# A change to a kernel

A Trainium2 kernel in raw Bass. Each change is traced through the code before it is run; then its result is given, and at the end why.

## The inputs

From the reference program:

~~~python
D_MODEL = 1024
BATCH = 1
SEQ = 256
DEPTH = 2
N_A = DEPTH // 2
N_B = DEPTH - N_A
Q_BLOCK = 128
RMS_EPS = 1e-6
FOX_HEADS = 16
FOX_HEAD_DIM = D_MODEL // FOX_HEADS
FOX_WIDTH = FOX_HEADS * FOX_HEAD_DIM
MLA_HEADS = 16
MLA_NOPE = 64
MLA_ROPE = 32
MLA_V = 64
KV_RANK = 4 * MLA_V
Q_RANK = 12 * MLA_V
ROPE_THETA = 10000.0
D_FF = ((8 * D_MODEL // 3 + 255) // 256) * 256
DEPTH_2 = 1
CHUNK = 64
N_MEM = 256
EPS = 1e-6
SB_HEADS = 8
SB_HEAD_DIM = 64
SB_WIDTH = SB_HEADS * SB_HEAD_DIM
SB_Q_BLOCK = 128
GDN_HEADS = 4
GDN_HEAD_DIM = 128
GDN_WIDTH = GDN_HEADS * GDN_HEAD_DIM
CONV_WIDTH = 4
X_HEADS = 4
X_HEAD_DIM = D_MODEL // X_HEADS
PEER_HEADS = 8
PEER_KEYS = 128
PEER_EXPERTS = PEER_KEYS * PEER_KEYS
PEER_TOPK = 16
PEER_QDIM = 256
PEER_TOKEN_BLOCK = 128
IN_SPLIT_SIZES = (SB_WIDTH, SB_WIDTH, SB_WIDTH, GDN_WIDTH, GDN_WIDTH, GDN_WIDTH, GDN_WIDTH,
                  GDN_HEADS, GDN_HEADS, D_MODEL, D_MODEL)
_drawn_inputs = setup_inputs
def setup_inputs(seed=0):
    out = dict(first_inputs(seed))
    for name, value in second_inputs(seed + 1).items():
        if name != "x":
            out[name + "_2"] = value
    return out
def setup_inputs(seed=0):
    import zlib
    import numpy as np
    out = dict(_drawn_inputs(seed))
    spreads = {}
    factors = {'kv_norm': 4.293,
     'ckv_norm': 3.917,
     'cq_norm': 5.163,
     'gdn_norm_g_2': 4.373,
     'g_cross_2': 6.994,
     'g_mem_2': 6.084,
     'g_final_2': 8.03,
     'g_peer_2': 8.0}
    for name, (base, spread) in spreads.items():
        noise = np.random.default_rng([zlib.crc32(name.encode()), seed]).standard_normal(out[name].shape)
        drawn = base * np.exp(spread * noise) if base else spread * noise
        out[name] = __import__('jax').numpy.asarray(drawn.astype(out[name].dtype))
    for name, factor in factors.items():
        out[name] = (out[name] * factor).astype(out[name].dtype)
    return out
~~~

## The kernel

This version passes the check below. Parts that the changes do not touch are left out, as marked.

~~~python
from contextlib import ExitStack, contextmanager
import numpy as np
import concourse.bass as bass
from concourse import mybir
F32, F32R, U32, I32 = mybir.dt.float32, mybir.dt.float32r, mybir.dt.uint32, mybir.dt.int32
ALU, ACT = mybir.AluOpType, mybir.ActivationFunctionType
AX = mybir.AxisListType.X
ds = bass.ds
P = 128
NT = 2
S = NT * P
D = 1024
KC = D // P
DFF = 2816
FB = DFF // P
EPS = 1e-6
NEG = -1e30
TWO_PI = 6.283185307179586
PAIRS = 8
KVR, QR, ROPE, NOPE = 256, 768, 32, 64
SBW, GH, XD = 512, 4, 256
TOPK, PH = 16, 8
# ... lines 23 to 74 left out
    def add(self, sem, n=1):
        if self.i is None:
            self.base[sem] = self.base.get(sem, 0) + n
        else:
            self.local[sem] = self.local.get(sem, 0) + n
    def due(self, sem):
        fixed = self.base.get(sem, 0) + self.local.get(sem, 0)
        per = self.per.get(sem.name, 0) if self.i is not None else 0
        return self.i * per + fixed if per else fixed
    def next(self, sem, n=1):
        self.add(sem, n)
        return self.due(sem)
    @contextmanager
    def loop(self, label, n):
        key = f"{self.name}:{label}"
        self.per = self.per_iter.get(key, {})
        with self.eng.Fori(0, n) as i:
            self.i = i
            yield i
        found = {s.name: k for s, k in self.local.items()}
        self.per_iter[key] = found
        for s, k in self.local.items():
            self.base[s] = self.base.get(s, 0) + n * k
        self.local, self.i, self.per = {}, None, {}
def program(nc, a, out, per_iter):
    with ExitStack() as ctx:
# ... lines 101 to 103 left out
        def sem(name):
            if name not in sems:
                sems[name] = ctx.enter_context(nc.semaphore(name))
            return sems[name]
# ... lines 108 to 115 left out
        ps = ctx.enter_context(nc.psum_tensor("ps", [P, 8, 512], F32))
        CT = sb("CT", [P, NCONST])
        SLOT, SLOTR = zip(*(twin(f"SLOT{s}", [P, 4096]) for s in range(4)))
        H = sb("H", [P, NT, D])
        XS = sb("XS", [P, NT, D])
        XT, XTR = twin("XT", [P, KC, S])
        XT2, XT2R = twin("XT2", [P, KC, S])
        V = sb("V", [P, NT, D])
        OT, OTR = twin("OT", [P, KC, S])
# ... lines 125 to 127 left out
        SS = sb("SS", [P, 16])
        RS = sb("RS", [P, 16])
        BF = sb("BF", [P, 16])
        SM = sb("SM", [P, 64])
        def const(name, rows=P):
# ... lines 133 to 135 left out
        def arena(off, *shape, parts=P):
            n = int(np.prod(shape))
            v = AR[0:parts, off:off + n]
            assert off + n <= 18200, (off, n)
            if len(shape) == 1:
                return v
            names = "abcde"[:len(shape)]
            return v.rearrange(f"p ({' '.join(names)}) -> p {' '.join(names)}", **{m: k for m, k in zip(names, shape)})
        def halves(off, *shape):
            return view(ARH[:, off:off + int(np.prod(shape))], *shape)
        def view(x, *shape):
            names = "abcde"[:len(shape)]
            return x.rearrange(f"p ({' '.join(names)}) -> p {' '.join(names)}", **{m: k for m, k in zip(names, shape)})
# ... lines 149 to 154 left out
        XHL = (XTR, XT2R)
# ... lines 156 to 165 left out
        WPAD = view(SLOT[3][:, 2 * D:2 * D + KC * P], KC, P)
# ... lines 167 to 179 left out
        SQ = arena(6180, 8, S)
# ... lines 181 to 191 left out
        ST = arena(17444, 512)
# ... lines 193 to 206 stand in the diff
        CAND, CANDR = arena(1984, NT, 256), arena(2496, NT, 256)
# ... lines 208 to 223 left out
        SMALL = sb("SMALL", [P, 128])
        GSM, AEXP, GDNG = SMALL[:, 0:8], SMALL[:, 8:12], SMALL[:, 12:13]
        GZ, GL, GG = (view(SMALL[:, 16 + 8 * n_:24 + 8 * n_], NT, 4) for n_ in range(3))
# ... lines 227 to 230 left out
        full = {r: [sem(f"full_{r}{b}") for b in range(8)] for r in "va"}
        free = {r: [sem(f"free_{r}{b}") for b in range(8)] for r in "va"}
        here = [sem(f"slot_here{s}") for s in range(4)]
        used = [sem(f"slot_used{s}") for s in range(4)]
        raw_here = [sem(f"raw_here{s}") for s in range(4)]
        split = [sem("pair_split"), sem("pair_split"), sem("split2"), sem("split3")]
# ... lines 237 to 250 left out
        def columns(x, g):
            return view(x[:], KC, 512)[:, :, g % 2 * S:g % 2 * S + S]
# ... lines 253 to 261 left out
        def gcol(name, k, n):
            o = g_at[name] + k
            return GCOL[:, o:o + n]
        def rows(w, c0, c1):
            return w[:, c0:c1].rearrange("(k p) n -> p k n", p=P)
        x_in, mem_in = a["x"][0].rearrange("(t p) d -> p t d", p=P), a["mem_2"][0].rearrange("(t p) d -> p t d", p=P)
# ... lines 268 to 270 left out
        w_uv = a["w_uv"].rearrange("(k p) h d -> p k (h d)", p=P)
# ... lines 272 to 282 left out
        def _(sp):
            T = Tally(sp, "sp", per_iter)
            def fill(s, *pairs, arrival=here):
                sp.wait_ge(used[s], T.due(used[s]))
                for dst, src in pairs:
                    sp.dma_start(dst, src).then_inc(arrival[s], 16)
                T.add(used[s])
            def slot(s, *shape):
                return view(SLOT[s][:, 0:int(np.prod(shape))], *shape)
# ... lines 292 to 301 left out
            def dyn(w, off, n=P):
                return w[:, ds(off, n)].rearrange("(k p) n -> p k n", p=P)
# ... lines 304 to 317 stand in the diff
                r0 = g_at[name]
                sp.dma_start(SLOT[0][r0:r0 + src.shape[0], 0:P], src).then_inc(here[0], 16)
            T.add(used[0])
            fill(2, (slot(2, KC, 512), rows(fw, 2048, 2560)))
            sp.dma_start(WF[:], rows(fw, 3072, 3088)).then_inc(sem("wf_here"), 16)
# ... lines 323 to 330 left out
            sp.wait_ge(sem("cumt_ready"), 1)
            sp.wait_ge(sem("pads_ready"), 1)
            sp.dma_start(KT[64:80, 0, :], CUMT).then_inc(sem("negcum_here"), 16)
            sp.dma_start(KT[0:16, 1, :], CUMT).then_inc(sem("negcum_here"), 16)
# ... lines 335 to 352 stand in the diff
                fill(1, (slot(1, 2, P), src))
            queries(0, rows(w_uq, 0, 2 * P))
# ... lines 355 to 371 stand in the diff
            sp.wait_ge(used[0], T.due(used[0]))
            fill(0, (slot(0, KC, 8), rows(w_in, 3584, 3592)))
            for k_, name in enumerate(("gdn_a_log_2", "gdn_dt_bias_2")):
                sp.dma_start(GSM[:, 4 * k_:4 * k_ + 4], a[name].to_broadcast([P, 4])).then_inc(sem("gsm_here"), 16)
            sp.dma_start(GDNG, a["gdn_norm_g_2"].rearrange("o d -> d o")).then_inc(sem("gsm_here"), 16)
            for n_, s_ in enumerate((3, 2, 3, 2)):
                fill(s_, (slot(s_, KC, 512), rows(w_in, 3592 + 512 * n_, 4104 + 512 * n_)))
# ... lines 379 to 394 stand in the diff
                fill(1, (SUBK[:], a["subkeys_turned"][:, ds(h * 2, 2), :]))
            sp.wait_ge(used[1], T.due(used[1]))
# ... lines 397 to 409 left out
        def _(pe):
            T = Tally(pe, "pe", per_iter)
            pending = []
            def first(ins):
                if pending:
                    ins.then_inc(pending.pop(0), 1)
            def take(*banks):
                for b in banks:
                    pe.wait_ge(free["v"][b], T.due(free["v"][b]))
                    pe.wait_ge(free["a"][b], T.due(free["a"][b]))
            evacuated = take
            def release(s):
                pending.append(used[s])
# ... lines 423 to 426 left out
            def group(outp, pairs):
                pairs = list(pairs)
                for n_, (l, r) in enumerate(pairs):
                    m = pe.matmul(outp, l, r, start=(n_ == 0), stop=(n_ == len(pairs) - 1))
                    if n_ < len(pairs) - 1:
                        first(m)
                return m
            def tr(outp, src):
                return pe.transpose(outp, src, IDENT)
            def slot(s, *shape):
                return view(SLOT[s][:, 0:int(np.prod(shape))], *shape)
# ... lines 438 to 556 left out
            def thirds(l, r):
                return [(l(0), r(0)), (l(0), r(1)), (l(1), r(0))]
            def grown_group(outp, parts):
                for k, pairs in enumerate(parts):
                    if k % 2 == 0:
                        evacuated(k // 2)
# ... lines 563 to 568 stand in the diff
                assert not pending
                def blocks(start=False, stop=False):
# ... lines 571 to 694 left out
# ... lines 695 to 701 stand in the diff
# ... lines 702 to 786 left out
            for t in range(NT):
# ... lines 788 to 794 stand in the diff
                take(6 + t)
                grown_group(ps[:, 6 + t, :], [[(cols(XT, t, k), slot(2, KC, 512)[:, k, :])] for k in range(KC)]).then_inc(full["v"][6 + t], 1)
# ... lines 797 to 1018 left out
# ... lines 1019 to 1025 stand in the diff
                T.add(free["a"][b])
            def cross_scores(t, h):
# ... lines 1028 to 1030 left out
                m = group(ps[:, b, h % 2 * S:h % 2 * S + S], ((cols(QALL, t, 2 * h + c), KALL[:, 2 * h + c, :]) for c in range(2)))
                if h % 2 == 1:
# ... lines 1033 to 1039 stand in the diff
                w = (lambda k: V_HIGH[2 * c + k // 4][:, k % 4, :], lambda k: low_of(c, KC, 512)[:, k, :])
                group(ps[:, b, :], sum((thirds(lambda h: cols(XMHL[h], t, k), lambda h: w[h](k)) for k in range(KC)), [])).then_inc(full["v"][b], 1)
                T.add(free["v"][b])
# ... lines 1043 to 1074 left out
            for c in range(2):
# ... lines 1076 to 1094 stand in the diff
                if g % 2 == 1:
                    release(2 + g // 2)
            for h in range(D // XD):
# ... lines 1098 to 1113 stand in the diff
            take(4)
# ... lines 1115 to 1228 left out
        def _(act):
# ... lines 1230 to 1232 left out
            def signal(name):
                spare.append(len(spare) % 64)
                act.copy(ASCR[:, spare[-1]:spare[-1] + 1], CT[:, 0:1]).then_inc(sem(name) if isinstance(name, str) else name, 1)
            def root(n=NT):
                act.wait_ge(sem("rms_ready"), T.next(sem("rms_ready")))
                act.activation(RS[:, 0:n], RS[:, 0:n], ACT.Sqrt).then_inc(sem("rstd_ready"), 1)
# ... lines 1239 to 1263 left out
                act.copy(WGU[:, b, 0].rearrange("p g k n -> p (g k n)"), SLOT[b][:, 0:2 * KC * P]).then_inc(sem("high_ready"), 1)
# ... lines 1265 to 1267 left out
                act.copy(WDN[:, b, 0, :], SLOT[2 + b][:, 0:D]).then_inc(sem("high_ready"), 1)
# ... lines 1269 to 1272 left out
            def high_norm(dst, name):
                for g in range(4):
                    act.wait_ge(full["a"][g], T.next(full["a"][g]))
# ... lines 1276 to 1286 stand in the diff
                    for b in range(2):
# ... lines 1288 to 1294 left out
                for t in range(NT):
                    for c in range(2):
                        act.wait_ge(sem("grown"), T.next(sem("grown")))
                        m = act.activation(XS[:, t, c * 512:(c + 1) * 512], H[:, t, c * 512:(c + 1) * 512], ACT.Square,
                                           accum_out=SS[:, 10 + NT * c + t:11 + NT * c + t])
                m.then_inc(sem("squared"), 1)
# ... lines 1301 to 1305 left out
            act.copy(WFH, WF[:]).then_inc(sem("norm_high"), 1)
# ... lines 1307 to 1318 left out
            def fox_turned(i):
                act.wait_ge(full["a"][7], T.next(full["a"][7]))
                act.copy(OTHL[0][:, i, :], ps[:, 7, 0:S]).then_inc(sem("ot_high"), 1)
            act.wait_ge(sem("pads_ready"), 1)
            fox_copy(0)
            for i in range(PAIRS):
# ... lines 1325 to 1336 stand in the diff
                    m = act.activation(XT[:, k, :], ps[:, g, k % 2 * S:k % 2 * S + S], ACT.Copy, scale=gcol("attn1", k, 1))
# ... lines 1338 to 1357 left out
                act.copy(Q_HIGH[s], view(SLOT[s][:, 0:6 * 2 * P], 6, 2 * P)).then_inc(sem("high_ready"), 1)
# ... lines 1359 to 1364 left out
                m.then_inc(sem("norm_high"), 1)
# ... lines 1366 to 1389 left out
            ot_copy(PAIRS - 2)
# ... lines 1391 to 1397 stand in the diff
                    act.activation(PR[:, hh, 0:384], PR[:, hh, 0:384], ACT.Exp, scale=-1.0).then_inc(chain, 1)
# ... lines 1399 to 1418 left out
            def gate_out(n_, b):
# ... lines 1420 to 1442 stand in the diff
                for h in range(GH):
# ... lines 1444 to 1456 left out
            for lev in range(1, 6):
                for t in range(NT):
                    act.wait_ge(full["a"][t], T.next(full["a"][t]))
                    act.copy(PP[:, t, :], ps[:, t, :]).then_inc(free["a"][t], 1)
                if lev > 2:
                    gate_out(lev + 1, 6 + (lev - 1) % 2)
            signal("gt_ready")
# ... lines 1464 to 1493 stand in the diff
            def cross_exp(t):
# ... lines 1495 to 1502 left out
            def turned_copy(t):
                for b in range(2):
                    act.wait_ge(full["a"][b], T.next(full["a"][b]))
                    act.copy(PTALL[:, t, 4 * b:4 * b + 4, :], view(ps[:, b, :], 4, P)).then_inc(free["a"][b], 1)
            def cross_out(t):
# ... lines 1508 to 1531 stand in the diff
            cross_out(0)
            turned_copy(1)
            def root_of(t):
                act.wait_ge(sem("rms_ready"), T.next(sem("rms_ready")))
                act.activation(RS[:, t:t + 1], RS[:, t:t + 1], ACT.Sqrt).then_inc(sem("rstd_ready"), 1)
# ... lines 1537 to 1576 left out
            m.then_inc(sem("squared"), 1)
            act.wait_ge(sem("rms_ready"), T.next(sem("rms_ready")))
# ... lines 1579 to 1583 left out
        def _(pool):
# ... lines 1585 to 1589 left out
            def quarter(s, g, low=False):
                if g == 0 or low and g == 2:
                    pool.wait_ge(here[s], T.next(here[s], 16))
                ks = slice(2 * g, 2 * g + 2)
# ... lines 1594 to 1597 left out
                pool.tensor_copy(HIGH[s][:, ks, :], raw).then_inc(sem("pool_high"), 1)
                pool.wait_ge(sem("pool_high"), T.next(sem("pool_high")))
# ... lines 1600 to 1605 left out
            for n_ in range(PAIRS):
                p = n_ % 2
                pool.wait_ge(here[p], T.next(here[p], 32))
# ... lines 1609 to 1614 stand in the diff
                for j in range(RING):
                    if j == LATE and first:
# ... lines 1617 to 1623 left out
        def _(dve):
            T = Tally(dve, "dve", per_iter)
            chain = sem("dve_chain")
            TT, TS, STT = dve.tensor_tensor, dve.tensor_scalar, dve.scalar_tensor_tensor
# ... lines 1628 to 1633 left out
                dve.reciprocal(RS[:, 0:n], RS[:, 0:n]).then_inc(sem("rms_ready"), 1)
                dve.wait_ge(sem("rstd_ready"), T.next(sem("rstd_ready")))
            spare = []
            def signal(name):
                spare.append(34 + len(spare) % 24)
                dve.tensor_copy(SM[:, spare[-1]:spare[-1] + 1], SM[:, 33:34]).then_inc(sem(name), 1)
# ... lines 1640 to 1648 left out
            def scale_rows(dst, src, w):
                for c0 in range(0, w, 512):
                    part = slice(c0, min(c0 + 512, w))
                    for t in range(NT):
                        m = TS(dst[:, t, part], src[:, t, part], RS[:, t:t + 1], None, ALU.mult)
                    m.then_inc(sem("xs_ready"), 1)
# ... lines 1655 to 1692 left out
                dve.wait_ge(sem("squared"), T.next(sem("squared")))
# ... lines 1694 to 1725 left out
            def low(out_, x, high):
                return TT(out_, x, high.bitcast(F32), ALU.subtract)
# ... lines 1728 to 1732 left out
                dve.wait_ge(sem("high_ready"), T.next(sem("high_ready")))
# ... lines 1734 to 1743 left out
            def low_norm(dst, high, name):
                for g in range(4):
                    dve.wait_ge(sem("norm_high"), T.next(sem("norm_high")))
                    for k in (2 * g, 2 * g + 1):
                        m = STT(dst[:, k, :], ps[:, g, k % 2 * S:k % 2 * S + S], gcol(name, k, 1), high[:, k, :].bitcast(F32), ALU.mult, ALU.subtract)
                    m.then_inc(free["v"][g], 1)
                    T.add(free["v"][g])
                    settled(g)
            def first_gu():
                dve.wait_ge(sem("high_ready"), T.next(sem("high_ready"), 2))
# ... lines 1754 to 1763 left out
                        dve.wait_ge(sem("high_ready"), T.next(sem("high_ready")))
# ... lines 1765 to 1770 left out
            def absolute(out_, x):
                return STT(out_, x, -1.0, x, ALU.mult, ALU.max)
# ... lines 1773 to 1792 left out
            dve.wait_ge(sem("norm_high"), T.next(sem("norm_high")))
# ... lines 1794 to 1832 left out
            def turned_low(i):
                dve.wait_ge(sem("ot_high"), T.next(sem("ot_high")))
                TT(OTHL[1][:, i, :], ps[:, 7, 0:S], OTHL[0][:, i, :].bitcast(F32), ALU.subtract).then_inc(free["v"][7], 1)
                T.add(free["v"][7])
            for i in range(PAIRS):
                fox_scores(i)
# ... lines 1839 to 1844 stand in the diff
            ffn(0)
# ... lines 1846 to 1902 left out
                dve.wait_ge(sem("high_ready"), T.next(sem("high_ready")))
# ... lines 1904 to 1907 left out
                dve.wait_ge(sem("norm_high"), T.next(sem("norm_high")))
# ... lines 1909 to 1983 left out
# ... lines 1984 to 1990 stand in the diff
                    for c in (2 * b, 2 * b + 1):
                        tap, src = gcol("conv", j * 12 + c, 1), PRE[:, c, j:j + S]
# ... lines 1993 to 1999 stand in the diff
            T.add(free["v"][0])
# ... lines 2001 to 2007 stand in the diff
            softplus(GZ, GZ, GL).then_inc(chain, 1)
            dve.wait_ge(chain, T.next(chain))
            STT(GG, GZ, -1.0, outer(AEXP, NT), ALU.mult, ALU.mult).then_inc(chain, 1)
            dve.wait_ge(chain, T.next(chain))
            signal("heads_ready")
            for n_ in range(4):
                dve.wait_ge(full["v"][4 + n_], T.next(full["v"][4 + n_]))
# ... lines 2015 to 2021 stand in the diff
            dve.wait_ge(chain, T.next(chain))
# ... lines 2023 to 2029 stand in the diff
            dve.wait_ge(sem("decays_ready"), T.next(sem("decays_ready")))
            STT(G[:, 0:4, :], G[:, 0:4, :], float(P) ** -0.5, SQ[:, 0:4, :], ALU.mult, ALU.mult)
            TT(G[:, 4:8, :], G[:, 4:8, :], SQ[:, 4:8, :], ALU.mult).then_inc(chain, 1)
# ... lines 2033 to 2162 left out
            gated_up(1, 0)
# ... lines 2164 to 2201 stand in the diff
                    dve.wait_ge(full["v"][b], T.next(full["v"][b]))
                    m = dve.tensor_reduce(SM[:, 4 * t + 2 * g:4 * t + 2 * g + 2], view(ps[:, b, :], 2, S), AX, ALU.max, negate=True)
                m.then_inc(sem("max_ready"), 1)
            def cross_weights(t):
                dve.wait_ge(sem("probs_ready"), T.next(sem("probs_ready")))
# ... lines 2207 to 2224 stand in the diff
                dve.wait_ge(full["v"][b], T.next(full["v"][b]))
# ... lines 2226 to 2236 left out
                dve.reciprocal(RS[:, own], RS[:, own]).then_inc(sem("rms_ready"), 1)
                dve.wait_ge(sem("rstd_ready"), T.next(sem("rstd_ready")))
# ... lines 2239 to 2354 left out
                dve.reciprocal(RS[:, t:t + 1], RS[:, t:t + 1]).then_inc(sem("rms_ready"), 1)
# ... lines 2356 to 2364 left out
                dve.wait_ge(sem("rstd_ready"), T.next(sem("rstd_ready")))
# ... lines 2366 to 2375 left out
                dve.wait_ge(sem("squared"), T.next(sem("squared")))
# ... lines 2377 to 2435 left out
def kernel(**inputs):
# ... lines 2437 to 2439 left out
    arrays, aps = {}, {}
# ... lines 2441 to 2443 left out
    turned = np.asarray(inputs["peer_subkeys_2"])[0].transpose(3, 0, 1, 2).reshape(P, 2 * PH, P)
# ... lines 2445 to 2453 left out
    arrays["in_peer_uv"] = np.concatenate([np.asarray(inputs["peer_u_2"])[0], np.asarray(inputs["peer_v_2"])[0]], 1)
# ... lines 2455 to 2460 stand in the diff
~~~

## The check

Each version is built for the chip and then run in the instruction-level simulator with its race detector on. The run must end, and the outputs must be finite and agree with the reference within bounds. A version can fail by a data race, a semaphore race, a deadlock, NaN or inf, wrong values, a read of memory that it has not written, or a refusal by the build. The simulator fills memory that was never written with NaN and refuses most reads of bytes that still belong to an earlier tile. The race detector takes semaphore waits and drains, with what follows from them, as order. Queue order serves between TensorE's matmuls and transposes, except in the row-tile case below; on another engine it does not order a compute instruction's write after an earlier compute instruction's read, whatever the distance. It also counts as data races, when nothing orders them, two engines on one PSUM bank and 32-partition quadrant, reads included; two matmuls from different row tiles of one tiling mode into one bank and quadrant; and two Pool instructions in which different Q7 cores both read or both write the same 16 partitions, the cores being counted from each operand's start partition. A wait on an engine's compute instruction covers its earlier compute instructions. Most reads of SBUF or PSUM bytes last written under another tensor's name are refused, padding included.

## Change 1, to the kernel above

~~~diff
--- before.py
+++ after.py
@@ -193,14 +193,20 @@
         VN, OI = view(ROWG[:], NT, 512), V[:, :, 0:512]
         GT = (view(XT2[:].rearrange("p a b -> p (a b)"), NT, D), XS)
         MG = arena(4096, NT, D)
-        MEM = arena(8228, NT, D)
+        MEM = view(SLOT[1][:, 2 * D:4 * D], NT, D)
+        MEM_PARTS = (XT2R, XTR)
         XMHL = (halves(10276, KC, S), halves(8228, KC, S))
         KALL, QALL = arena(12324, KC, S), arena(14372, KC, S)
         PALL, PTALL = arena(0, NT, D), arena(2048, NT, KC, P)
-        MSCR = arena(13348, NT, D)
-        KQ_HIGH = [halves(at, KC, S) for at in (4096, 6144, 0, 2048)]
-        V_HIGH = [halves(4096, 4, 512), halves(6144, 4, 512)]
-        V_HIGH += [x[:].rearrange("p a b -> p (a b)").rearrange("p (a b) -> p a b", a=4) for x in (OTR, XTR)]
+        CQ_HIGH = [halves(at, KC, S) for at in (0, 2048, 6144, 4096)]
+        OT_FOURS = OTR[:].rearrange("p a b -> p (a b)").rearrange("p (a b) -> p a b", a=4)
+        V_HIGH = [halves(14372, 4, 512), OT_FOURS, OT_FOURS, halves(6144, 4, 512)]
+        def upper(s, at, twin_=False):
+            return view((SLOTR if twin_ else SLOT)[s][:, at:at + KC * S], KC, S)
+        OT_W = OTR[:]
+        CK_AT = [(2, D), (0, 2 * D), (0, 2 * D), (3, D)]
+        CK_HIGH = [OT_W, upper(1, 2 * D, True), upper(1, 2 * D, True), OT_W]
+        CK_KEYS = [SLOT[2][:, 3 * D:3 * D + 512], SLOT[2][:, 3 * D:3 * D + 512], SLOT[3][:, 3 * D:3 * D + 512], SLOT[3][:, 3 * D + 512:4 * D]]
         QP = arena(0, 2, S)
         SC, SCR = arena(768, NT, 2, P), arena(1280, NT, 2, P)
         TV, TIF = arena(1792, NT, 2, 16), arena(1920, NT, 2, 16)
@@ -304,14 +310,35 @@
             def two_tiles(w, c0=0, arrival=here):
                 for c in range(2):
                     fill(2 + c, (slot(2 + c, KC, 512), rows(w, c0 + 512 * c, c0 + 512 * c + 512)), arrival=arrival)
-            def ffn(l):
+            def ffn(l, after={}):
                 wg, wu, wd = a["w_gate"][l], a["w_up"][l], a["w_down"][l]
-                with T.loop(f"ffn{l}", FB // 2) as i:
+                def blocks(at):
                     for b in range(2):
                         w = slot(b, 2, KC, P)
-                        fill(b, (w[:, 0], dyn(wg, i * 256 + b * P)), (w[:, 1], dyn(wu, i * 256 + b * P)), arrival=raw_here)
+                        fill(b, (w[:, 0], dyn(wg, at + b * P)), (w[:, 1], dyn(wu, at + b * P)), arrival=raw_here)
                     for b in range(2):
-                        fill(2 + b, (SLOT[2 + b][:, 0:D], wd[ds(i * 256 + b * P, P), :]), arrival=raw_here)
+                        fill(2 + b, (SLOT[2 + b][:, 0:D], wd[ds(at + b * P, P), :]), arrival=raw_here)
+                ahead = max(after) + 1
+                for n_ in range(ahead):
+                    blocks(n_ * 256)
+                    if n_ in after:
+                        after[n_]()
+                with T.loop(f"ffn{l}", FB // 2 - ahead) as i:
+                    blocks((i + ahead) * 256)
+            wckv, wcq = a["w_ckv_2"][0], a["w_cq_2"][0]
+            def memory_weights(g):
+                s, at = CK_AT[g]
+                sp.dma_start(upper(s, at), rows(wckv, S * g, S * g + S)).then_inc(sem("memory_weights"), 16)
+            def keep_keys(gs):
+                sp.wait_ge(sem("keys_copied"), T.next(sem("keys_copied"), len(gs)))
+                for g in gs:
+                    sp.dma_start(a["kept_keys"][:, 512 * g:512 * g + 512], CK_KEYS[g]).then_inc(sem("kept"), 16)
+                T.add(sem("kept"), 16 * len(gs))
+            def keep_memory():
+                sp.wait_ge(sem("memory_step"), 2)
+                for h in range(2):
+                    sp.dma_start(a["kept_memory"][h], MEM_PARTS[h][:].bitcast(F32)).then_inc(sem("kept"), 16)
+                T.add(sem("kept"), 32)
             sp.dma_start(IDENT, a["consts"][:, 0:P]).then_inc(sem("ident_here"), 16)
             sp.dma_start(H[:], x_in).then_inc(sem("x_here"), 16)
             for name, src in GAINS:
@@ -335,18 +362,22 @@
             wo = a["fox_w_o"][0]
             for i in range(2, PAIRS):
                 pair(i)
+                if i == 3:
+                    sp.dma_start(MEM, mem_in).then_inc(sem("mem_here"), 16)
                 if i < 6:
                     s, ks = 2 + (i - 2) // 2, slice(i % 2 * 4, i % 2 * 4 + 4)
                     if i % 2 == 0:
                         sp.wait_ge(used[s], T.due(used[s]))
                         T.add(used[s])
                     sp.dma_start(slot(s, KC, 512)[:, ks, :], rows(wo, 512 * (s - 2), 512 * (s - 1))[:, ks, :]).then_inc(here[s], 16)
-            ffn(0)
+            ffn(0, {1: lambda: memory_weights(0), 4: keep_memory})
+            T.add(used[2])
             fill(0, (slot(0, KC, 288), rows(a["w_kv_a"], 0, 288)))
             sp.dma_start(POSI[:], a["positions"].to_broadcast([P, S])).then_inc(sem("pos_here"), 16)
             fill(1, (slot(1, 4, QR), w_dq[:, 0:4, :]))
+            fill(3, (WPAD, rows(a["w_krope"], 0, P)), (slot(3, 2, D), w_uv))
             fill(2, (slot(2, 4, QR), w_dq[:, 4:8, :]))
-            fill(3, (WPAD, rows(a["w_krope"], 0, P)), (slot(3, 2, D), w_uv))
+            keep_keys([0])
             def queries(s, src):
                 fill(s, (slot(s, QR // P, 2 * P), src), arrival=raw_here)
             def keys(src):
@@ -355,17 +386,29 @@
             keys(w_uk[:, :, 0:P])
             queries(3, rows(w_uq, 2 * P, 4 * P))
             keys(w_uk[:, :, P:2 * P])
+            sp.wait_ge(sem("kept"), T.due(sem("kept")))
+            for h in range(2):
+                sp.dma_start(MEM_PARTS[h][:].bitcast(F32), a["kept_memory"][h]).then_inc(sem("mem_here"), 16)
+            memory_weights(1)
             with T.loop("mla", PAIRS // 2 - 1) as i:
                 for n_, s in enumerate((0, 3)):
                     queries(s, dyn(w_uq, i * 4 * P + (4 + 2 * n_) * P, 2 * P))
                     keys(w_uk[:, :, ds(i * 2 * P + (2 + n_) * P, P)])
             two_tiles(a["mla_w_o"][0])
-            ffn(1)
+            def last_memory_weights():
+                memory_weights(2)
+                memory_weights(3)
+                keep_keys([1])
+            ffn(1, {0: lambda: T.add(used[0]), 1: last_memory_weights})
             row_gain(a["final_norm"].rearrange("(o d) -> o d", o=1))
+            sp.wait_ge(sem("kept"), T.due(sem("kept")))
             fill(2, (slot(2, KC, 512), rows(w_in, 1024, 1536)))
             qk(rows(w_in, 0, P), rows(w_in, SBW, SBW + P))
+            keep_keys([2, 3])
+            T.add(used[3])
             with T.loop("sb", 3) as i:
                 qk(dyn(w_in, i * P + P), dyn(w_in, i * P + (SBW + P)))
+            sp.wait_ge(sem("kept"), T.due(sem("kept")))
             for n_, s_ in enumerate((3, 2, 3)):
                 fill(s_, (slot(s_, KC, 512), rows(w_in, 1536 + 512 * n_, 2048 + 512 * n_)))
             fill(2, (slot(2, KC, 512), rows(w_in, 3072, 3584)))
@@ -379,16 +422,14 @@
             fill(0, (slot(0, 4, D), a["w_sb_up_2"][0].rearrange("(k p) n -> p k n", p=P)))
             fill(1, (slot(1, 4, D), a["w_gdn_up_2"][0].rearrange("(k p) n -> p k n", p=P)))
             sp.wait_ge(sem("state_ready"), 1)
-            sp.dma_start(MEM, mem_in).then_inc(sem("mem_here"), 16)
+            for h in range(2):
+                sp.dma_start(XMHL[h].bitcast(F32), a["kept_memory"][h]).then_inc(sem("mem_here"), 16)
             two_tiles(a["w_mix_out_2"][0])
-            wckv, wcq = a["w_ckv_2"][0], a["w_cq_2"][0]
-            for c0 in (0, D):
-                for s_ in range(2):
-                    fill(s_, (slot(s_, KC, 512), rows(wckv, c0 + 512 * s_, c0 + 512 * s_ + 512)), arrival=raw_here)
-                if c0 == 0:
-                    two_tiles(wcq, arrival=raw_here)
-                else:
-                    two_tiles(a["w_co_2"][0])
+            sp.dma_start(KALL, view(a["kept_keys"], KC, S)).then_inc(sem("mem_here"), 16)
+            for s_ in range(2):
+                fill(s_, (slot(s_, KC, 512), rows(wckv, D + 512 * s_, D + 512 * s_ + 512)), arrival=raw_here)
+            two_tiles(wcq, arrival=raw_here)
+            two_tiles(a["w_co_2"][0])
             row_gain(a["g_peer_2"])
             def head_weights(h):
                 fill(0, (XT2[:].rearrange("p a b -> p (a b)"), a["w_pq_by_head"][ds(h, 1)].rearrange("o p c -> p (o c)")))
@@ -563,6 +604,28 @@
                     for n_, (l, r) in enumerate(pairs):
                         m = pe.matmul(outp, l, r, start=(k == 0 and n_ == 0), stop=(k == len(parts) - 1 and n_ == len(pairs) - 1))
                 return m
+            def memory_turned():
+                pe.wait_ge(sem("memory_step"), T.next(sem("memory_step")))
+                for g in range(KC // 2):
+                    b = 4 + g
+                    take(b)
+                    for n_ in range(4):
+                        k = 2 * g + n_ // 2
+                        m = tr(ps[:, b, n_ * P:(n_ + 1) * P], MEM[:, n_ % 2, k * P:(k + 1) * P])
+                        if n_ < 3:
+                            first(m)
+                    m.then_inc(full["a"][b], 1)
+                    T.add(free["a"][b])
+            def memory_keys(g, b):
+                pe.wait_ge(sem("memory_step"), g + 3)
+                s, at = CK_AT[g]
+                w = (CK_HIGH[g], upper(s, at, True))
+                take(b)
+                for c in range(2):
+                    m = group(ps[:, b, c * S:(c + 1) * S],
+                              sum((thirds(lambda h: w[h][:, k, c * P:(c + 1) * P], lambda h: MEM_PARTS[h][:, k, :]) for k in range(KC)), []))
+                m.then_inc(full["a"][b], 1)
+                T.add(free["a"][b])
             def ffn(l):
                 turned(XS, KC, reader="a")
                 flush()
@@ -695,7 +758,10 @@
             fox_out(1, [KC - 1])
             release(2)
             row_thirds(3, (2, 3), OTHL, 4, loads=2)
+            memory_turned()
             ffn(0)
+            memory_keys(0, 7)
+            release(2)
             turned(XS, KC, freer="a")
             pe.wait_ge(here[3], T.next(here[3], 32))
             take(4)
@@ -788,7 +854,13 @@
                 out_part(t, [KC - 1])
             release(2)
             row_tile(3, (2, 3), OT)
+            pe.wait_ge(sem("mem_here"), 48)
+            memory_keys(1, 5)
+            release(0)
             ffn(1)
+            memory_keys(2, 6)
+            memory_keys(3, 7)
+            release(3)
             turned(XS, KC)
             pe.wait_ge(here[2], T.next(here[2], 16))
             for t in range(NT):
@@ -1019,7 +1091,7 @@
             def chunk_pair(X, s_, g, b):
                 pe.wait_ge(split[s_], T.next(split[s_]))
                 take(b)
-                w = (KQ_HIGH[g], columns(SLOTR[s_], g))
+                w = (CQ_HIGH[g], columns(SLOTR[s_], g))
                 for c in range(2):
                     m = group(ps[:, b, c * S:(c + 1) * S], sum((thirds(lambda h: w[h][:, k, c * P:(c + 1) * P], lambda h: X[h][:, k, :]) for k in range(KC)), []))
                 m.then_inc(full["a"][b], 1)
@@ -1033,7 +1105,7 @@
                     m.then_inc(full["v"][b], 1)
                     T.add(free["a"][b])
             def mem_values(c, t):
-                b = 4 + 2 * c + t
+                b = 6 - 2 * c + t
                 take(b)
                 if t == 0:
                     pe.wait_ge(split[c], T.next(split[c], 2))
@@ -1076,19 +1148,16 @@
                 take(2 + c)
                 co(XT2, 2 + c, 2 + c, 0, range(KC))
             merged_turned(1)
-            turned(MEM, KC, (4, 5, 6, 7), reader="a")
             evacuated(0, 1)
             for c in range(2):
                 take(2 + c)
                 co(XT2, 2 + c, 2 + c, 1, range(KC))
                 release(2 + c)
-            evacuated(4, 5, 6, 7)
-            for g in range(4):
-                if g == 3:
-                    turned(XS, KC, (0, 1, 2, 3), reader="a")
-                chunk_pair(XMHL, g // 2, g, 4 + g)
-                if g % 2 == 1:
-                    release(g // 2)
+            pe.wait_ge(sem("mem_here"), 96)
+            mem_values(0, 0)
+            turned(XS, KC, (0, 1, 2, 3), reader="a")
+            mem_values(0, 1)
+            release(0)
             evacuated(0, 1, 2, 3)
             for g in range(4):
                 chunk_pair(XHL, 2 + g // 2, g, 4 + g)
@@ -1098,16 +1167,13 @@
                 evacuated(4 + h)
                 for t in range(NT):
                     cross_scores(t, h)
-            mem_values(0, 0)
-            mem_values(0, 1)
-            release(0)
             mem_values(1, 0)
             probs_turned(0)
             mem_values(1, 1)
             release(1)
-            evacuated(4, 5, 6)
+            evacuated(6, 7)
             cross_mix(0, range(4))
-            evacuated(7)
+            evacuated(4, 5)
             cross_mix(0, range(4, KC))
             evacuated(2)
             pe.wait_ge(here[2], T.next(here[2], 16))
@@ -1276,11 +1342,29 @@
                     for k in (2 * g, 2 * g + 1):
                         m = act.activation(dst[:, k, :], ps[:, g, k % 2 * S:k % 2 * S + S], ACT.Copy, scale=gcol(name, k, 1))
                     m.then_inc(sem("norm_high"), 1)
+            def memory_columns(g):
+                b = 4 + g
+                act.wait_ge(full["a"][b], T.next(full["a"][b]))
+                for k in (2 * g, 2 * g + 1):
+                    m = act.activation(XT[:, k, :], ps[:, b, k % 2 * S:k % 2 * S + S], ACT.Copy, scale=gcol("mem", k, 1))
+                m.then_inc(free["a"][b], 1)
+            def copy_keys(g, b):
+                act.wait_ge(full["a"][b], T.next(full["a"][b]))
+                act.copy(CK_KEYS[g], ps[:, b, :]).then_inc(free["a"][b], 1)
+                signal("keys_copied")
             def ffn(l):
                 for b in range(2):
                     high_gu(b)
+                if l == 0:
+                    memory_columns(0)
                 root()
+                if l == 1:
+                    copy_keys(1, 5)
                 high_norm(XH[:, 0], f"ffn{l}")
+                if l == 0:
+                    for g in range(1, 4):
+                        memory_columns(g)
+                    signal("memory_scalar")
                 for b in range(2):
                     high_dn(b)
                 with T.loop(f"ffn{l}", FB // 2 - 1) as i:
@@ -1325,12 +1409,23 @@
                 two_probs()
                 if i < PAIRS - 1:
                     fox_copy(2 * i + 2)
+                if i == PAIRS - 1:
+                    act.wait_ge(sem("rms_ready"), T.next(sem("rms_ready")))
+                    act.activation(RS[:, 14:16], RS[:, 14:16], ACT.Sqrt).then_inc(sem("memory_scalar"), 1)
                 turned_probs()
                 if i:
                     fox_turned(i - 1)
+                if i in (4, 5):
+                    t = i - 4
+                    if t == 0:
+                        act.wait_ge(sem("mem_here"), T.next(sem("mem_here"), 16))
+                    m = act.activation(XS[:, t, :], MEM[:, t, :], ACT.Square, accum_out=SS[:, 14 + t:15 + t])
+                    if t == 1:
+                        m.then_inc(sem("squared"), 1)
             fox_turned(PAIRS - 1)
             ffn(0)
             root()
+            copy_keys(0, 7)
             for g in range(4):
                 act.wait_ge(sem("norm_low"), T.next(sem("norm_low")))
                 for k in (2 * g, 2 * g + 1):
@@ -1391,7 +1486,9 @@
             ot_copy(PAIRS - 1)
             ffn(1)
             root()
+            copy_keys(2, 6)
             root()
+            copy_keys(3, 7)
             def sb_soft():
                 for hh in range(2):
                     act.wait_ge(sem("absz_ready"), T.next(sem("absz_ready")))
@@ -1420,23 +1517,23 @@
                 c, t = n_ // 2, n_ % 2
                 act.wait_ge(full["a"][b], T.next(full["a"][b]))
                 act.activation(GT[c // 2][:, t, c % 2 * 512:c % 2 * 512 + 512], ps[:, b, :], ACT.Sigmoid).then_inc(free["a"][b], 1)
-            act.wait_ge(sem("pad_ready"), T.next(sem("pad_ready")))
+            act.wait_ge(sem("gdn_step"), T.next(sem("gdn_step")))
             for n_, b in enumerate((0, 7, 2, 3, 4, 5)):
                 act.wait_ge(full["a"][b], T.next(full["a"][b]))
                 act.copy(PRE[:, 2 * n_:2 * n_ + 2, CONV - 1:], view(ps[:, b, :], 2, S)).then_inc(free["a"][b], 1)
                 signal("pre_ready")
-            act.wait_ge(sem("conv_ready"), T.next(sem("conv_ready")))
+            act.wait_ge(sem("gdn_step"), T.next(sem("gdn_step")))
             act.activation(G[:], G[:], ACT.Silu).then_inc(sem("silu_ready"), 1)
-            act.wait_ge(sem("gates_ready"), T.next(sem("gates_ready")))
+            act.wait_ge(sem("gdn_step"), T.next(sem("gdn_step")))
             act.activation(BT[:], BA[:, :, 0:4], ACT.Sigmoid)
             act.activation(AEXP, GSM[:, 0:4], ACT.Exp)
             softplus_part(GL).then_inc(sem("ln_ready"), 1)
             for t in range(NT):
                 act.wait_ge(full["a"][6 + t], T.next(full["a"][6 + t]))
                 act.activation(V[:, t, 512:], ps[:, 6 + t, :], ACT.Silu).then_inc(free["a"][6 + t], 1)
-            act.wait_ge(sem("rnorm_ready"), T.next(sem("rnorm_ready")))
+            act.wait_ge(sem("gdn_step"), T.next(sem("gdn_step")))
             act.activation(SQ[:], SQ[:], ACT.Sqrt).then_inc(sem("decays_ready"), 1)
-            act.wait_ge(sem("sums_ready"), T.next(sem("sums_ready")))
+            act.wait_ge(sem("gdn_step"), T.next(sem("gdn_step")))
             act.activation(EX, RAW, ACT.Exp).then_inc(sem("decays_ready"), 1)
             for t in range(NT):
                 act.wait_ge(sem("dec_ready"), T.next(sem("dec_ready")))
@@ -1464,30 +1561,20 @@
             for t in range(NT):
                 act.wait_ge(full["a"][2 + t], T.next(full["a"][2 + t]))
                 act.copy(WT[:, t, :], ps[:, 2 + t, :]).then_inc(free["a"][2 + t], 1)
-            act.wait_ge(sem("mem_here"), T.next(sem("mem_here"), 16))
-            for t in range(NT):
-                m = act.activation(MSCR[:, t, :], MEM[:, t, :], ACT.Square, accum_out=SS[:, 14 + t:15 + t])
-            m.then_inc(sem("squared"), 1)
             root(8)
             gate_out(7, 2)
             signal("gt_ready")
-            root()
-            for g in range(4):
-                b = 4 + g
-                act.wait_ge(full["a"][b], T.next(full["a"][b]))
-                for k in (2 * g, 2 * g + 1):
-                    m = act.activation(XMHL[0][:, k, :], ps[:, b, k % 2 * S:k % 2 * S + S], ACT.Copy, scale=gcol("mem", k, 1))
-                m.then_inc(sem("norm_high"), 1)
             def high_columns(s, g):
                 if g % 2 == 0:
                     act.wait_ge(raw_here[s], T.next(raw_here[s], 16))
-                act.copy(KQ_HIGH[g], columns(SLOT[s], g)).then_inc(sem("high_ready"), 1)
+                act.copy(CQ_HIGH[g], columns(SLOT[s], g)).then_inc(sem("high_ready"), 1)
             def high_chunks(c, q):
                 if q == 0:
                     act.wait_ge(raw_here[c], T.next(raw_here[c], 16))
                 act.copy(V_HIGH[2 * c + q], chunks(SLOT[c], q)).then_inc(sem("high_ready"), 1)
-            for g in range(4):
-                high_columns(g // 2, g)
+            high_chunks(0, 0)
+            act.wait_ge(raw_here[1], T.due(raw_here[1]) + 16)
+            high_chunks(0, 1)
             def pair_copy(dst, g, scale):
                 act.wait_ge(full["a"][4 + g], T.next(full["a"][4 + g]))
                 act.mul(dst[:, 2 * g:2 * g + 2, :], view(ps[:, 4 + g, :], 2, S), scale).then_inc(free["a"][4 + g], 1)
@@ -1508,24 +1595,18 @@
                 for g in range(2):
                     act.wait_ge(full["a"][2 + g], T.next(full["a"][2 + g]))
                     act.copy(OT[:, 4 * g:4 * g + 4, t * P:(t + 1) * P], view(ps[:, 2 + g, :], 4, P)).then_inc(free["a"][2 + g], 1)
-            pair_copy(KALL, 0, 1.0)
+            root()
             high_columns(2, 0)
-            pair_copy(KALL, 1, 1.0)
+            high_norm(XHL[0], "cross")
             high_columns(2, 1)
-            root()
-            pair_copy(KALL, 2, 1.0)
             high_columns(3, 2)
-            high_norm(XHL[0], "cross")
-            pair_copy(KALL, 3, 1.0)
             high_columns(3, 3)
             pair_copy(QALL, 0, 0.0625)
-            high_chunks(0, 0)
+            high_chunks(1, 0)
             pair_copy(QALL, 1, 0.0625)
-            high_chunks(0, 1)
             pair_copy(QALL, 2, 0.0625)
-            high_chunks(1, 0)
+            high_chunks(1, 1)
             pair_copy(QALL, 3, 0.0625)
-            high_chunks(1, 1)
             cross_exp(0)
             cross_exp(1)
             turned_copy(0)
@@ -1609,6 +1690,26 @@
                 pool.tensor_copy(HIGH[p], view(SLOT[p][:, 0:2 * KC * P], 2, KC, P)).then_inc(weight_high, 1)
                 for q in ((), (), (), (0,), (1, 2), (3, 4), (5, 6), (7,))[n_]:
                     quarter(2 + q // 4, q % 4, low=True)
+            pool.wait_ge(sem("memory_scalar"), 1)
+            for t in range(NT):
+                m = pool.tensor_scalar(MEM[:, t, :], MEM[:, t, :], RS[:, 14 + t:15 + t], None, ALU.mult)
+            m.then_inc(sem("memory_step"), 1)
+            def low_halves(out_, x, high):
+                for k in (0, KC // 2):
+                    ks = slice(k, k + KC // 2)
+                    m = pool.tensor_tensor(out_[:, ks, :], x[:, ks, :], high[:, ks, :].bitcast(F32), ALU.subtract)
+                m.then_inc(sem("memory_step"), 1)
+            pool.wait_ge(sem("memory_scalar"), 2)
+            pool.tensor_copy(MEM_PARTS[0][:], XT[:]).then_inc(sem("pool_high"), 1)
+            pool.wait_ge(sem("pool_high"), T.next(sem("pool_high")))
+            low_halves(MEM_PARTS[1], XT, MEM_PARTS[0])
+            for g in range(4):
+                s, at = CK_AT[g]
+                if g != 3:
+                    pool.wait_ge(sem("memory_weights"), T.next(sem("memory_weights"), 16 if g < 2 else 32))
+                pool.tensor_copy(CK_HIGH[g], upper(s, at)).then_inc(sem("pool_high"), 1)
+                pool.wait_ge(sem("pool_high"), T.next(sem("pool_high")))
+                low_halves(upper(s, at, True), upper(s, at), CK_HIGH[g])
             pairs = a["peer_uv"]
             def gather(t, first=False):
                 pool.wait_ge(sem("expert_ready"), T.next(sem("expert_ready")))
@@ -1839,6 +1940,11 @@
                 attend_tail(i, between=(lambda: low_pair(i + 2)) if i + 2 < PAIRS else None)
                 if i:
                     turned_low(i - 1)
+                if i == PAIRS - 2:
+                    dve.wait_ge(sem("squared"), T.next(sem("squared")))
+                    TS(RS[:, 14:16], SS[:, 14:16], 1.0 / D, EPS, ALU.mult, ALU.add).then_inc(chain, 1)
+                    dve.wait_ge(chain, T.next(chain))
+                    dve.reciprocal(RS[:, 14:16], RS[:, 14:16]).then_inc(sem("rms_ready"), 1)
             turned_low(PAIRS - 1)
             first_gu()
             residual(lambda c, t: ((6, 0), (2, 3))[c][t])
@@ -1984,7 +2090,7 @@
             settled(5)
             dve.memset(PRE[:, :, 0:CONV - 1], 0.0).then_inc(chain, 1)
             dve.wait_ge(chain, T.next(chain))
-            dve.memset(ST[:], 0.0).then_inc(sem("pad_ready"), 1)
+            dve.memset(ST[:], 0.0).then_inc(sem("gdn_step"), 1)
             for b in range(6):
                 dve.wait_ge(sem("pre_ready"), T.next(sem("pre_ready")))
                 for j in range(CONV):
@@ -1993,7 +2099,7 @@
                         m = TS(G[:, c, :], src, tap, None, ALU.mult) if j == 0 else STT(G[:, c, :], src, tap, G[:, c, :], ALU.mult, ALU.add)
                     m.then_inc(chain, 1)
                     dve.wait_ge(chain, T.next(chain))
-            signal("conv_ready")
+            signal("gdn_step")
             dve.wait_ge(sem("gsm_here"), T.next(sem("gsm_here"), 48))
             dve.wait_ge(full["v"][0], T.next(full["v"][0]))
             dve.tensor_copy(BA[:], view(ps[:, 0, 0:16], NT, 8)).then_inc(free["v"][0], 1)
@@ -2001,7 +2107,7 @@
             settled(0)
             TT(GZ, BA[:, :, 4:8], outer(GSM[:, 4:8], NT), ALU.add).then_inc(chain, 1)
             dve.wait_ge(chain, T.next(chain))
-            absolute(GL, GZ).then_inc(sem("gates_ready"), 1)
+            absolute(GL, GZ).then_inc(sem("gdn_step"), 1)
             dve.wait_ge(sem("silu_ready"), T.next(sem("silu_ready")))
             TT(SQ[:], G[:, 0:8, :], G[:, 0:8, :], ALU.mult).then_inc(sem("sq_ready"), 1)
             dve.wait_ge(sem("ln_ready"), T.next(sem("ln_ready")))
@@ -2015,7 +2121,7 @@
                 TS(SQ[:, 2 * n_:2 * n_ + 2, :], view(ps[:, 4 + n_, :], 2, S), EPS, None, ALU.add).then_inc(free["v"][4 + n_], 1)
                 T.add(free["v"][4 + n_])
             settled(4, 5, 6, 7)
-            dve.reciprocal(SQ[:], SQ[:]).then_inc(sem("rnorm_ready"), 1)
+            dve.reciprocal(SQ[:], SQ[:]).then_inc(sem("gdn_step"), 1)
             dve.wait_ge(full["v"][1], T.next(full["v"][1]))
             dve.tensor_copy(RAW[:, 16:32], ps[:, 1, 16:32])
             dve.tensor_copy(RAW[:, 0:8], ps[:, 1, 0:8]).then_inc(chain, 1)
@@ -2023,7 +2129,7 @@
             TT(RAW[:, 8:16], ps[:, 1, 8:16], RAW[:, 0:8], ALU.subtract).then_inc(free["v"][1], 1)
             T.add(free["v"][1])
             settled(1)
-            signal("sums_ready")
+            signal("gdn_step")
             for t in range(NT):
                 dve.wait_ge(full["v"][2 + t], T.next(full["v"][2 + t]))
                 TT(view(DEC[:, t, :], GH, P), outer(const("dmask"), GH), view(ps[:, 2 + t, :], GH, P), ALU.subtract).then_inc(sem("dec_ready"), 1)
@@ -2164,38 +2270,32 @@
             merged_copy(0)
             gated_up(1, 1)
             merged(1)
-            dve.wait_ge(sem("squared"), T.next(sem("squared")))
-            TS(RS[:, 0:NT], SS[:, 14:14 + NT], 1.0 / D, EPS, ALU.mult, ALU.add).then_inc(chain, 1)
-            dve.wait_ge(chain, T.next(chain))
-            dve.reciprocal(RS[:, 0:NT], RS[:, 0:NT]).then_inc(sem("rms_ready"), 1)
-            dve.wait_ge(sem("rstd_ready"), T.next(sem("rstd_ready")))
-            scale_rows(MEM, MEM, D)
             def low_columns(s, g):
                 dve.wait_ge(sem("high_ready"), T.next(sem("high_ready")))
-                low(columns(SLOTR[s], g), columns(SLOT[s], g), KQ_HIGH[g]).then_inc(split[s], 1)
+                low(columns(SLOTR[s], g), columns(SLOT[s], g), CQ_HIGH[g]).then_inc(split[s], 1)
             def low_chunks(c, q):
                 dve.wait_ge(sem("high_ready"), T.next(sem("high_ready")))
                 low(chunks(SLOTR[c], q), chunks(SLOT[c], q), V_HIGH[2 * c + q]).then_inc(split[c], 1)
+            def mem_values(c, t):
+                b = 6 - 2 * c + t
+                dve.wait_ge(full["v"][b], T.next(full["v"][b]))
+                dve.tensor_copy(V[:, t, c * 512:(c + 1) * 512], ps[:, b, :]).then_inc(free["v"][b], 1)
+                T.add(free["v"][b])
             merged_copy(1)
             mixed(0)
-            dve.wait_ge(sem("norm_high"), T.next(sem("norm_high"), 4))
-            for g in range(4):
-                for k in (2 * g, 2 * g + 1):
-                    m = STT(XMHL[1][:, k, :], ps[:, 4 + g, k % 2 * S:k % 2 * S + S], gcol("mem", k, 1), XMHL[0][:, k, :].bitcast(F32), ALU.mult, ALU.subtract)
-                m.then_inc(free["v"][4 + g], 1)
-                T.add(free["v"][4 + g])
-            for g in range(4):
-                low_columns(g // 2, g)
+            low_chunks(0, 0)
+            low_chunks(0, 1)
             mixed(1)
             scaled(XS, H, D, squared=True)
             low_columns(2, 0)
+            low_norm(XHL[1], XHL[0], "cross")
             low_columns(2, 1)
-            low_norm(XHL[1], XHL[0], "cross")
             low_columns(3, 2)
             low_columns(3, 3)
-            low_chunks(0, 0)
-            low_chunks(0, 1)
+            mem_values(0, 0)
+            mem_values(0, 1)
             low_chunks(1, 0)
+            low_chunks(1, 1)
             def cross_max(t):
                 for g in range(2):
                     b = 2 * t + g
@@ -2207,18 +2307,10 @@
                 dve.reciprocal(SM[:, 16 + 4 * t:20 + 4 * t], SM[:, 8 + 4 * t:12 + 4 * t]).then_inc(chain, 1)
                 dve.wait_ge(chain, T.next(chain))
                 TT(view(PALL[:, t, :], D // XD, S), view(PALL[:, t, :], D // XD, S), inner(SM[:, 16 + 4 * t:20 + 4 * t], S), ALU.mult).then_inc(sem("weighted"), 1)
-            def mem_values(c, t):
-                b = 4 + 2 * c + t
-                dve.wait_ge(full["v"][b], T.next(full["v"][b]))
-                dve.tensor_copy(V[:, t, c * 512:(c + 1) * 512], ps[:, b, :]).then_inc(free["v"][b], 1)
-                T.add(free["v"][b])
             cross_max(0)
             cross_max(1)
-            low_chunks(1, 1)
             cross_weights(0)
             cross_weights(1)
-            mem_values(0, 0)
-            mem_values(0, 1)
             mem_values(1, 0)
             mem_values(1, 1)
             def grown(t, c, b):
@@ -2455,6 +2547,8 @@
     for name, v in arrays.items():
         aps[name[3:]] = nc.dram_tensor(name, v.shape, mybir.dt.from_np(v.dtype), kind="ExternalInput").ap()
     out = nc.dram_tensor("out_0", (1, S, D), F32, kind="ExternalOutput").ap()
+    aps["kept_memory"] = nc.dram_tensor("kept_memory", (2, P, KC, S), F32, kind="Internal").ap()
+    aps["kept_keys"] = nc.dram_tensor("kept_keys", (P, KC * S), F32, kind="Internal").ap()
     program(nc, aps, out, PER_ITER)
     r = run_bass_kernel_spmd(nc, [arrays], core_ids=[0])
     return r.results[0]["out_0"]
~~~

### Trace

1. Hunks in order.
- Layout: MEM moves to SLOT[1][2D:4D]. MEM_PARTS is (XT2R, XTR). CQ_HIGH, CK_AT, CK_HIGH and CK_KEYS are new, and V_HIGH has new places.
- SP: the ffn is peeled; memory_weights, keep_keys and keep_memory are added; used[0], used[2] and used[3] tallies change; kept_memory and kept_keys are reloaded.
- PE: memory_turned (banks 4–7), memory_keys (banks 7, 5, 6, 7), mem_values banks 6, 7, 4, 5.
- ACT: memory_columns, copy_keys, the squares in the fox loop, gdn_step, new order in cross.
- Pool: scaling and splitting of memory and its key weights.
- DVE: memory norm moved to the fox loop, gdn_step, low_chunks first.
- Host: two Internal DRAM tensors.

2. Semaphore names. Five names merge into gdn_step. DVE raises it at the ST memset (1), conv (2), absolute (3), reciprocal (4) and sums (5); ACT waits 1 to 5 in that same order. Memory_weights, keys_copied, kept, memory_step and memory_scalar are new, so the net growth is one name. The total is left out.

3. Memory norm. `pair(i)` fills 2·KC·P = 2048 words, so MEM at 2048..4095 of slot 1 is apart. ACT waits mem_here 16 at i=4 and raises squared at i=5; DVE waits it at i=6 and raises rms_ready; ACT takes the root at i=7 and raises memory_scalar to 1. No rstd_ready is raised and none is awaited. Pool scales both t and raises memory_step to 1. No cycle appears.

4. memory_step. The increments are: scale 1, low part 2, then 3, 4, 5, 6 for g=0..3. PE waits 1, then `g + 3`: 3, 4, 5, 6. SP waits 2. Pool is the only source, so these agree.

5. ffn(0) on SP. ahead = 5, the loop runs 6, so 5 + 6 = 11 = FB // 2, and `(i + ahead) * 256` covers 5..10. Weights for g=0 go to SLOT[2][D:3D] after blocks(1), whose fill(2) waits used[2]; ffn uses only 0:D there. keep_memory waits memory_step 2, which needs ACT's high_norm, ahead of the block loop. No deadlock.

6. Release counts. PE adds release(2) after key 0, and SP `T.add(used[2])` precedes the next fill(2). release(0) before ffn(1) is matched by the add after blocks(0), so blocks(1) waits for key 1 before SLOT[0][2D:] is refilled. release(3) is matched before the fills of slot 3. Counts close.

7. Pool weights. Waits are 16, 32, 64. Two g's arrive together in the last, so no partial count is trusted. CK_HIGH[2] reuses CK_HIGH[1]; wait 64 follows SP's used[0] wait, which follows PE's key 1. g=3 rewrites OTR after the row_tile that read OT. Closed by that chain. MEM bytes overwritten by CK_HIGH[1] are read by the transposes before memory_scalar 2.

8. DRAM traffic. kept reaches 32 (memory), 48 (key 0), 64, 96. The reload of MEM_PARTS waits 48; slot 2 is refilled after 64; the last wait is 96, before slot 3 is refilled. mem_here is 16, 48, 80, 96; PE waits 48 and 96, each a full total with later DMAs issued behind SP waits. DRAM reads after writes close.

9. Who may overwrite the sources of those DMAs? keep_memory's `sp.dma_start(a["kept_memory"][h], MEM_PARTS[h][:].bitcast(F32))` reads XT2R and XTR. XTR is the twin of XT. The next printed writer of XT is ACT after ffn(0): `m = act.activation(XT[:, k, :], ps[:, g, ...], ACT.Copy, scale=gcol("attn1", k, 1))`. What orders this write after the DMA's read?

10. The DMA's only increment is kept, and only SP waits on kept. The first such wait is `sp.wait_ge(sem("kept"), T.due(sem("kept")))`, at 48, after both keys fills and the queries fills. Reaching it needs `queries(0, ...)` to pass used[0], the slot with w_kv_a, whose PE use by printed order follows the attn1 normalisation in XT. It also needs keys_copied 1, raised by ACT just before that write. So this wait comes after ACT's write and cannot guard it.

11. Other paths to ACT. copy_keys(0, 7) waits PE, which waits memory_step 3 from Pool; both descend from Pool's writes of XTR, not from the DMA. norm_low comes from DVE, which has no printed kept wait. The raw_here waits of blocks 5..10 concern later DMAs on the same SP queue. The Trainium skill's DMA page says that within one queue of one SDMA engine a completed later descriptor means the earlier one has finished reading. On silicon that makes the overwrite unlikely to matter. The stated detector, however, takes semaphore waits and drains as order, with an engine's instruction covering its earlier ones; it does not say that one DMA's semaphore covers another DMA. The kernel itself waits on kept before refilling slots 2 and 3. The suspicion stays open.

12. Is the same fault present for the keys? Slot 2's 3D block is rewritten by the fill with mla_w_o, which SP issues behind kept 48, and then by key 1 in ffn(1), behind mem_here 48, which is behind kept 48. Closed. fill(2, (slot(2, 4, QR))) ends at word 3072 = 3D, so it misses that block.

13. Cross section, semaphores. high_ready order on ACT: chunks(0,0), (0,1), columns 2,0 / 2,1 / 3,2 / 3,3, chunks(1,0), (1,1). DVE takes the same order. PE mem_values(0,0) waits split[0] twice, fed before mixed(1). release(3) rides on its first group, so wcq in slot 3 can arrive before chunk_pair needs it. DVE frees banks 6 and 7 after low_columns(3,3), which needs no later PE work. No deadlock.

14. Cross section, bytes. V_HIGH[0] and QALL share 14372..16419; pair_copy(QALL, 0) waits bank 4, issued after both mem_values(0, ·). OTR is reused for V_HIGH[2] behind that same wait. V_HIGH[3] shares 6144 with CQ_HIGH[2]; high_chunks(1,1) follows pair_copy(QALL, 2), so chunk_pair 2 has ended. cross_mix waits banks 6, 7 then 4, 5, matching the new mem_values. These close.

15. XMHL and KALL are loaded by DMA right after state_ready and the w_mix_out fills. Earlier tenants of 8228..14371 stand in left-out lines, so no fault is set down there.

16. Weighing. Values, counts and waits agree throughout. The one open point is the overwrite of XT by ACT after ffn(0) against keep_memory's read of XTR: no printed semaphore wait joins them, and the kept wait lies behind the write on every schedule. If the detector credits queue order of DMA reads, the version passes. The forecast is a data race there, held with moderate confidence.

Verdict before the run: it fails with a data race (chance of passing: 46 in 100).

### Result

The version passed the check. It also gave the right result on a Trainium2 chip.

## Why change 1 passed

A near version read memory that it had not written, or went out of bounds:

~~~text
RuntimeError: Attempt to read data for sbuf tensor XT2 (id: 21) accessed memory that's potentially conflicting with
  - XT2_R_55 (line 114, 
~~~

From that version to this one:

~~~diff
--- before.py
+++ after.py
@@ -338,5 +338,5 @@
                 sp.wait_ge(sem("memory_step"), 2)
                 for h in range(2):
-                    sp.dma_start(a["kept_memory"][h], (XT2, XT)[h][:]).then_inc(sem("kept"), 16)
+                    sp.dma_start(a["kept_memory"][h], MEM_PARTS[h][:].bitcast(F32)).then_inc(sem("kept"), 16)
                 T.add(sem("kept"), 32)
             sp.dma_start(IDENT, a["consts"][:, 0:P]).then_inc(sem("ident_here"), 16)
@@ -389,5 +389,5 @@
             sp.wait_ge(sem("kept"), T.due(sem("kept")))
             for h in range(2):
-                sp.dma_start((XT2, XT)[h][:], a["kept_memory"][h]).then_inc(sem("mem_here"), 16)
+                sp.dma_start(MEM_PARTS[h][:].bitcast(F32), a["kept_memory"][h]).then_inc(sem("mem_here"), 16)
             memory_weights(1)
             with T.loop("mla", PAIRS // 2 - 1) as i:
@@ -424,5 +424,5 @@
             sp.wait_ge(sem("state_ready"), 1)
             for h in range(2):
-                sp.dma_start(arena((10276, 8228)[h], KC, S), a["kept_memory"][h]).then_inc(sem("mem_here"), 16)
+                sp.dma_start(XMHL[h].bitcast(F32), a["kept_memory"][h]).then_inc(sem("mem_here"), 16)
             two_tiles(a["w_mix_out_2"][0])
             sp.dma_start(KALL, view(a["kept_keys"], KC, S)).then_inc(sem("mem_here"), 16)
~~~

The place most easily broken is the storage of the memory parts, where two tensor names cover the same bytes. The check's text states the deciding rule: most reads of SBUF or PSUM bytes last written under another tensor's name are refused.

Pool writes the high part with `pool.tensor_copy(MEM_PARTS[0][:], XT[:])`, and `MEM_PARTS = (XT2R, XTR)`, so those bytes are last written under XT2's twin. The near version saved them from `(XT2, XT)[h][:]`. Its message fits that read: a read for tensor XT2 conflicting with `XT2_R_55`. The passing line reads `MEM_PARTS[h][:].bitcast(F32)`, which keeps the writer's name and changes only the dtype.

The other two differing lines are writes. Had only the first been repaired, `thirds(lambda h: w[h][:, k, c * P:(c + 1) * P], lambda h: MEM_PARTS[h][:, k, :])` would read the twin after a DMA wrote XT2 or XT; `XMHL` would meet a plain `arena` write likewise. A refusal there is likely, not run.

The in-place `low_halves(MEM_PARTS[1], XT, MEM_PARTS[0])` holds by the same rule: each half of XT is read under the name ACT wrote, before XTR replaces it.

The near version's refusal is about names. The bytes would be the same, so harm from it on a chip is not shown.

The trace in hindsight. Steps 11 and 16 went wrong. Step 16 made a race of ACT's `m = act.activation(XT[:, k, :], ...)` after `keep_memory`, because no wait on `kept` precedes it. Steps 9 and 10 hold: that write does come before the first wait on `kept`. Step 11 cited the fact against a race and then set it aside; it gave the check's rule without the words "with what follows from them". By the Trainium skill's DMA page, within one queue of one SDMA engine, completion of a later descriptor guarantees that an earlier one has finished reading.

`keep_memory` is issued after `blocks(4 * 256)` and before blocks 5 to 10 on SP. Those arrive on `raw_here`, and ffn(0) uses them before that write. Both are 128-partition transfers, so 16 engines each by that page's rule. The order was there to be found. That the detector credits it is likely, since the run raised no race; no message says so.

No step checked names. Step 9 quoted `MEM_PARTS[h][:].bitcast(F32)` and asked only about later overwrites, though the check's text gave the naming rule. The recounts of `kept` (32, 48, 64, 96) and `mem_here` (16, 48, 80, 96) are right.

To carry over. When a change saves and reloads a buffer that has a twin name, check that each DMA uses the name of the last writer and of the next reader. Before calling an overwrite of a DMA's source a race, look for a waited later DMA on the same queue and engines.
